# Hybrid layer: top-k sparse attention and retention heads between normalised projections

A Trainium2 kernel in raw Bass, and a series of changes to it. Each change is traced through the code, then its result is given.

The kernel normalises a 512 by 1024 input, projects it in eight chunks, runs top-k masked attention and retention on the parts, gates and mixes them, projects back and normalises the sum with the residual. The tensor engine walks 32 groups of input projection and 8 of output projection in `proj(g, q)`, four quarters of the contraction each, with the attention, index and retention matmuls placed between them by slot number. Operands are split into a high and a low `F32R` part: the scalar engine writes the high parts (`x_hi`, `split_hi`) and the vector engine the low parts (`x_lo`, `split_lo`). Weights pass through three raw slots and a ring of six split slots, PSUM is used as eight named banks, and the sync engine issues the loads and stores. Every order between engines comes from a counted semaphore, such as `xt_done`, `xhi_done`, `xlo_done` and `wlo_done` in the start-up phase.

## The inputs

The reference program's inputs, by name, type and shape:

~~~text
x: float32 [1, 512, 1024]
norm_gain: float32 [1, 1024]
w_in: float32 [1, 1024, 3908]
w_out: float32 [1, 1024, 1024]
final_gain: float32 [1024]
~~~

## The kernel

This version passes the check below. Parts that the changes do not touch are left out, as marked.

~~~python
from contextlib import ExitStack
import numpy as np
import concourse.bass as bass
from concourse import mybir
F32 = mybir.dt.float32
F32R = mybir.dt.float32r
ALU = mybir.AluOpType
ACT = mybir.ActivationFunctionType
P = 128
SEQ, D_MODEL = 512, 1024
MT = SEQ // P
KT = D_MODEL // P
HEADS, HD = 8, 64
ATT_W = HEADS * HD
IDX_HEADS, IDX_DIM = 4, 64
ROPE_HALF = HD // 4 // 2
ROPE_THETA = 500000.0
TOPK = min(256, SEQ // 4)
RH, RQK, RV = 4, 64, 128
RET_THETA = 10000.0
RET_HALF = RQK // 2
EPS = 1e-6
MASKED = -1e30
TAKEN = -3e38
NEVER = -2e38
IDX_W = IDX_HEADS * IDX_DIM + IDX_DIM + IDX_HEADS
BASE = 4 * ATT_W
CHUNKS = [("idx", BASE, IDX_W), ("q", 0, ATT_W), ("k", ATT_W, ATT_W), ("v", 2 * ATT_W, ATT_W),
# ... lines 29 to 32 left out
NCH = len(CHUNKS)
CW = 512
OUT_CH = D_MODEL // CW
KH = KT // 2
KQ = 2
QS = KT // KQ
UNITS = QS * (NCH + OUT_CH)
RAW, RING = 3, 6
GROUPS = NCH * MT
OUT_GROUPS = OUT_CH * MT
C_V, C_RQK, C_RV, C_RG, C_AG = 3, 4, 5, 6, 7
ATT0 = MT * C_RQK
PAIRS = HEADS // 2
STEPS = MT * PAIRS
RET0 = MT * C_RG
TOPK0 = 5
ROUNDS = TOPK // 8
TAB = {}
_at = 0
for _n, _w in (("att_cos", MT * ROPE_HALF), ("att_sin", MT * 2 * ROPE_HALF),
               ("ret_cos", MT * RET_HALF), ("ret_sin", MT * 2 * RET_HALF), ("decay", RH * P),
               ("xi", 2 * P), ("zeta", RH), ("g_chunk", 2), ("causal", P)):
    TAB[_n] = (_at, _at + _w)
    _at += _w
TAB_W = _at
def tables():
    t = np.zeros((P, TAB_W), np.float32)
    def put(name, a):
        lo, hi = TAB[name]
        t[:, lo:hi] = np.asarray(a, np.float32).reshape(P, hi - lo)
    def rope(half, theta):
        inv = np.float32(1.0) / (np.float32(theta) ** (np.arange(half, dtype=np.float32) / np.float32(half)))
        ang = (np.arange(SEQ, dtype=np.float32)[:, None] * inv[None, :]).astype(np.float32).astype(np.float64)
        c = np.cos(ang).reshape(MT, P, half).transpose(1, 0, 2)
        s = np.sin(ang).reshape(MT, P, half).transpose(1, 0, 2)
        return c, np.stack([-s, s], axis=2)
    c, s = rope(ROPE_HALF, ROPE_THETA)
# ... lines 70 to 83 left out
def unit_source(u, w_in, w_out):
    c = u // QS
    if c < NCH:
        _, c0, w = CHUNKS[c]
        src = w_in[0]
    else:
        c0, w, src = CW * (c - NCH), CW, w_out[0]
    k0 = KQ * (u % QS)
    return src[k0 * P:(k0 + KQ) * P, c0:c0 + w].rearrange("(k p) c -> p k c", p=P), w
def splits_at(slot):
    u = QS * (slot // MT + 1)
    return [x for x in {0: [u], 1: [u + 1], 3: [u + 2, u + 3]}.get(slot % MT, []) if x < UNITS]
def steps_before_mix(m):
    return min(STEPS, GROUPS - 2 + m - ATT0)
def block_after(slot):
    s = slot + 1 - ATT0
    return s // PAIRS if 0 <= s < STEPS and s % PAIRS == 0 else None
def rounds_at(slot):
    done = 0
    for g in range(TOPK0, slot + 1):
        n = min(4 if g <= 8 else 3 if g < ATT0 else 2, ROUNDS * (MT - 1) - done)
        done += n
    return range(done - n, done) if slot >= TOPK0 else range(0)
def transposed(g):
    c = g // MT
    if g < 0 or g >= GROUPS or c not in (0, 1, 2, C_RQK):
        return None
    return g if c < 3 else g - MT
def hymba_layer(nc, x, norm_gain, w_in, w_out, final_gain, table, out):
    with ExitStack() as ctx:
        def sb(name, shape, dt=F32):
            return ctx.enter_context(nc.sbuf_tensor(name, shape, dt))
        def sem(name):
            return ctx.enter_context(nc.semaphore(name))
        tab = sb("tab", [P, TAB_W])
        ident_t = sb("ident_t", [P, P])
        ident = ident_t[:, :]
        xT_hi = sb("xT_hi", [P, KT, SEQ], F32R)
        xT_lo = sb("xT_lo", [P, KT, SEQ], F32R)
        w_raw = sb("w_raw", [P, RAW, KQ * CW])
        w_hi = sb("w_hi", [P, RING, KQ * CW], F32R)
        w_lo = sb("w_lo", [P, RING, KQ * CW], F32R)
        with nc.sbuf_tensor("k_stack", [P, HEADS, SEQ], F32R) as k_stack:
            pass
        x_h = sb("x_h", [P, MT, D_MODEL])
        x_in, h_out = x_h, x_h
        qT = sb("qT", [P, PAIRS, SEQ])
        q_hl = sb("q_hl", [P, HEADS, P], F32R)
        q_lh = sb("q_lh", [P, HEADS, P], F32R)
        with nc.sbuf_tensor("idx_stack", [P, IDX_HEADS + 2, SEQ], F32R) as idx_stack:
# ... lines 134 to 138 left out
        kz = sb("kz", [P, MT, RH * RQK])
        zt = sb("zt", [P, 2, CW])
        w_idx = sb("w_idx", [P, MT, IDX_HEADS])
        keys = [None] + [sb(f"keys{b}", [P, (b + 1) * P]) for b in range(1, MT)]
# ... lines 143 to 146 left out
        mix = sb("mix", [P, MT, 2 * ATT_W])
        th = sb("th", [P, CW])
        tmp = sb("tmp", [P, CW])
        rope_a, rope_b = th, tmp
        junk = sb("junk", [P, CW])
        st_sb = sb("st_sb", [P, RH * P])
        state = zt[:, :, :].rearrange("p n (a e) -> p n a e", a=2)
        small = sb("small", [P, 128])
        gain_rows = st_sb[0:KT, 0:P]
        gain = small[:, 0:8]
        ssq, rstd, half_rstd = small[:, 8:12], small[:, 12:16], small[:, 16:20]
        row_max = small[:, 20:22]
        neg_max = small[:, 22:24]
        den = small[:, 24:40].rearrange("p (b h) -> p b h", b=2)
        rden, acoef = small[:, 40:48], small[:, 48:56]
        ret_ms, ret_r, rcoef = small[:, 56:60], small[:, 60:64], small[:, 64:68]
        out_ms, out_ms1, out_rstd = small[:, 68:76], small[:, 76:80], small[:, 80:84]
        minus_half, ms_eps = small[:, 84:88], small[:, 88:92]
        x_again = retT[:, 0:4, :]
        fgain = retT[:, 4:6, :].rearrange("p a c -> p (a c)")
        bank = [ctx.enter_context(nc.psum_tensor(f"bank{i}", [P, 512], F32)) for i in range(8)]
        proj_ps, score_ps, trans_ps, att_ps, mid_ps = bank[0:2], bank[2:4], bank[4:6], bank[6], bank[7]
        idx_ps = bank[2:6]
        tab_in, x_loaded, gain_in = sem("tab_in"), [sem(f"x_in{m}") for m in range(MT)], sem("gain_in")
        raw_in = [sem(f"raw_in{i}") for i in range(RAW)]
        again_in, fgain_in, stored = [sem(f"again_in{i}") for i in range(4)], sem("fgain_in"), sem("stored")
        ident_zero, ident_done = sem("ident_zero"), sem("ident_done")
        gain_t, gain_ok, xt_done, xhi_done, xlo_done = (sem(n) for n in ("gain_t", "gain_ok", "xt_done", "xhi_done", "xlo_done"))
        warmed, sq_even, sq_odd, minus_half_done, rstd_done, hrstd_done = (sem(n) for n in ("warmed", "sq_even", "sq_odd", "minus_half_done", "rstd_done", "hrstd_done"))
        whi_done, wlo_done, w_used, proj_done = sem("whi_done"), sem("wlo_done"), sem("w_used"), sem("proj_done")
        z_done, w_idx_done = sem("z_done"), sem("w_idx_done")
        rope_step, rope_done, t_done, t_evac, qx_done = (sem(n) for n in ("rope_step", "rope_done", "t_done", "t_evac", "qx_done"))
        idx_lo_done, idx_mm, relu_done, score_step, round_step, mask_done = (sem(n) for n in ("idx_lo_done", "idx_mm", "relu_done", "score_step", "round_step", "mask_done"))
        klo_done, q_hi_done, q_lo_done, qk_done, max_done, negmax_done, exp_done = (sem(n) for n in ("klo_done", "q_hi_done", "q_lo_done", "qk_done", "max_done", "negmax_done", "exp_done"))
        pt_done, pt_evac, pv_done, att_step, y_att_psum, att_mixed = (sem(n) for n in ("pt_done", "pt_evac", "pv_done", "att_step", "y_att_psum", "att_mixed"))
        tanh_done, rgate_done, agate_psum = (sem(n) for n in ("tanh_done", "rgate_done", "agate_psum"))
        state_zeroed, st_mm, st_evac, kv_mm, state_step, ret_mm, ret_sq, ret_step, y_ret_psum, ret_mixed = (
            sem(n) for n in ("state_zeroed", "st_mm", "st_evac", "kv_mm", "state_step", "ret_mm", "ret_sq", "ret_step", "y_ret_psum", "ret_mixed"))
        mixT_mm, mixhi_done, mixlo_done = sem("mixT_mm"), sem("mixhi_done"), sem("mixlo_done")
        h_added, h_gained, h_sq, h_step, left_ready, right_ready = (
            sem(n) for n in ("h_added", "h_gained", "h_sq", "h_step", "left_ready", "right_ready"))
        def T(name):
            lo, hi = TAB[name]
            return tab[:, lo:hi]
        def x_ps(m, k):
            return bank[2 + 2 * (m % 3) + k // KH][:, (k % KH) * P:(k % KH + 1) * P]
        block = ctx.enter_context(nc.Block())
        def cols(b):
            return (b + 1) * P
        @block.sync
        def _(sp):
            def load_x(m):
                sp.dma_start(x_in[:, m, :], x[0, m * P:(m + 1) * P, :]).then_inc(x_loaded[m], 16)
            load_x(0)
            sp.dma_start(gain_rows, norm_gain[0].rearrange("(k p) -> k p", p=P)).then_inc(gain_in, 16)
            for u in range(UNITS):
                src, w = unit_source(u, w_in, w_out)
                if u >= RAW:
                    sp.wait_ge(wlo_done, u - RAW + 1)
                dst = w_raw[:, u % RAW, :].rearrange("p (k c) -> p k c", k=KQ)[:, :, 0:w]
                sp.dma_start(dst, src).then_inc(raw_in[u % RAW], 16)
                if u == 0:
                    load_x(1)
                if u == 2:
                    load_x(2)
                    load_x(3)
                    sp.dma_start(tab[:, :], table).then_inc(tab_in, 16)
            sp.wait_ge(ret_mm, MT)
            sp.dma_start(x_again[:, 0, :], x[0, 0:P, 0:CW]).then_inc(again_in[0], 16)
            sp.dma_start(fgain, final_gain.rearrange("(a d) -> a d", a=1).broadcast_to([P, D_MODEL])).then_inc(fgain_in, 16)
            for i in range(1, OUT_GROUPS):
                n, m = i // MT, i % MT
                if i >= 4:
                    sp.wait_ge(h_gained, i - 3)
                    sp.wait_ge(h_sq, i - 3)
                sp.dma_start(x_again[:, i % 4, :], x[0, m * P:(m + 1) * P, n * CW:(n + 1) * CW]).then_inc(again_in[i % 4], 16)
            for m in range(MT):
                for n in range(2):
                    sp.wait_ge(right_ready if n else left_ready, m + 1)
                    sp.dma_start(out[0, m * P:(m + 1) * P, n * CW:(n + 1) * CW],
                                 h_out[:, m, n * CW:(n + 1) * CW]).then_inc(stored, 16)
            sp.wait_ge(stored, 16 * 2 * MT)
        @block.tensor
        def _(pe):
            pe.wait_ge(gain_in, 16)
            pe.wait_ge(ident_done, 1)
            pe.transpose(mid_ps[:, 0:KT], gain_rows, ident[0:KT, 0:KT]).then_inc(gain_t, 1)
            def transpose_x(m):
                pe.wait_ge(x_loaded[m], 16)
                for k in range(KT):
                    if m == MT - 1 and k % KH == 0:
                        pe.wait_ge(xlo_done, k + KH)
                    mm = pe.transpose(x_ps(m, k), x_in[:, m, k * P:(k + 1) * P], ident)
                    if k % KH == KH - 1:
                        mm.then_inc(xt_done, 1)
            transpose_x(0)
            transpose_x(1)
            def proj(g, q):
                c, m = g // MT, g % MT
                u, w = QS * c + q, CHUNKS[c][2] if c < NCH else CW
                if q == 0:
                    if 2 <= g < MT * C_RG + 2:
                        pe.wait_ge(z_done, g - 1)
                    elif MT * C_RG + 2 <= g < MT * C_AG + 2:
                        pe.wait_ge(rgate_done, g - 2 - MT * C_RG + 1)
                    elif MT * C_AG + 2 <= g < GROUPS + 2:
                        pe.wait_ge(agate_psum, g - 2 - MT * C_AG + 1)
                    elif g >= GROUPS + 2:
                        pe.wait_ge(h_added, g - 2 - GROUPS + 1)
                    if g < MT:
                        pe.wait_ge(xlo_done, KT * (g + 1))
                    if g >= GROUPS:
                        pe.wait_ge(mixlo_done, 2 * (m + 1))
                pe.wait_ge(wlo_done, u + 1)
                o = proj_ps[g % 2][:, 0:w]
                hi = w_hi[:, u % RING, :].rearrange("p (k c) -> p k c", k=KQ)
                lo = w_lo[:, u % RING, :].rearrange("p (k c) -> p k c", k=KQ)
                for kk in range(KQ):
                    k = KQ * q + kk
                    xh, xl = (t[:, k, m * P:(m + 1) * P] for t in (xT_hi, xT_lo))
                    first, last = k == 0, k == KT - 1
                    pe.matmul(o, xh, hi[:, kk, 0:w], start=first, stop=False)
                    pe.matmul(o, xh, lo[:, kk, 0:w], start=False, stop=False)
                    mm = pe.matmul(o, xl, hi[:, kk, 0:w], start=False, stop=last)
                if q == QS - 1:
                    mm.then_inc(proj_done, 1)
                elif m == MT - 1:
                    mm.then_inc(w_used, 1)
            def transpose_group(g):
# ... lines 276 to 279 left out
                if i == 0:
                    pe.wait_ge(xlo_done, 3 * KT)
                if i >= 1:
                    pe.wait_ge(t_evac, i)
                    pe.wait_ge(idx_lo_done, min(i, MT))
                if 2 * MT < i <= 3 * MT:
                    pe.wait_ge(klo_done, i - 2 * MT)
                for j in range(3 if g < MT else 4):
                    mm = pe.transpose(mid_ps[:, j * P:(j + 1) * P], zt[:, g % 2, j * P:(j + 1) * P], ident)
                mm.then_inc(t_done, 1)
            def index_logits(b):
                pe.wait_ge(idx_lo_done, b + 1)
                for h in range(IDX_HEADS):
                    n = IDX_HEADS * (b - 1) + h
                    if n >= IDX_HEADS:
                        pe.wait_ge(relu_done, n - IDX_HEADS + 1)
                    else:
                        pe.wait_ge(xlo_done, MT * KT)
                    q, o = idx_q[:, h, b * P:(b + 1) * P], idx_ps[h][:, 0:cols(b)]
                    pe.matmul(o, q, idx_kh[:, 0:cols(b)], start=True, stop=False)
                    pe.matmul(o, q, idx_kl[:, 0:cols(b)], start=False, stop=True).then_inc(idx_mm, 1)
            def values(s):
                b, p = s // PAIRS, s % PAIRS
                if p == 0 and b >= 1:
                    pe.wait_ge(y_att_psum, b)
                for hh in range(2):
                    h = 2 * p + hh
                    pe.wait_ge(pt_evac, 2 * s + hh + 1)
                    for j in range(b + 1):
                        mm = pe.matmul(att_ps[:, h * HD:(h + 1) * HD], probT[:, hh, j * P:(j + 1) * P],
                                       v_att[:, j, h * HD:(h + 1) * HD], start=(j == 0), stop=(j == b))
                mm.then_inc(pv_done, 1)
            def transpose_probs(s):
                b = s // PAIRS
                for hh in range(2):
                    pe.wait_ge(exp_done, 2 * s + hh + 1)
                    if s >= 1:
                        pe.wait_ge(pt_evac, 2 * s + hh - 1)
                    for m in range(MT):
                        if s == steps_before_mix(m):
                            pe.wait_ge(mixlo_done, 2 * m + hh + 1)
                    for j in range(b + 1):
                        mm = pe.transpose(trans_ps[hh][:, j * P:(j + 1) * P], prob[:, hh, j * P:(j + 1) * P], ident)
                    mm.then_inc(pt_done, 1)
            def scores(s):
                b, p = s // PAIRS, s % PAIRS
                pe.wait_ge(klo_done, MT)
                pe.wait_ge(q_lo_done, b + 1)
                for hh in range(2):
                    if s == 0:
                        pe.wait_ge(relu_done, IDX_HEADS * (MT - 1))
                    else:
                        pe.wait_ge(max_done, 2 * s + hh - 1)
                    h, o = 2 * p + hh, score_ps[hh][:, 0:cols(b)]
                    pe.matmul(o, q_hl[:, h, :], k_stack[:, h, 0:cols(b)], start=True, stop=False)
                    pe.matmul(o, q_lh[:, h, :], k_stack[:, h, 0:cols(b)], start=False, stop=True).then_inc(qk_done, 1)
            def ret_scores(n, hh):
                r = slice(64 * hh, 64 * hh + 64)
                if hh:
                    pe.wait_ge(st_mm, 2 * n + 1)
                else:
                    pe.wait_ge(t_evac, 4 * MT)
                    if n >= 1:
                        pe.wait_ge(y_ret_psum, n)
                for h in (hh, hh + 2):
                    mm = pe.matmul(mid_ps[:, h * P:(h + 1) * P], krT[r, h // 2, n * P:(n + 1) * P],
                                   qrT[r, h // 2, n * P:(n + 1) * P], start=True, stop=True)
                mm.then_inc(st_mm, 1)
            def ret_kv(n):
                pe.wait_ge(st_evac, n + 1)
                for h in range(RH):
                    r = 64 * (h % 2)
                    mm = pe.matmul(mid_ps[r:r + 64, (h // 2) * RV:(h // 2 + 1) * RV],
                                   kz[:, n, h * RQK:(h + 1) * RQK], v_ret[:, n, h * RV:(h + 1) * RV],
                                   start=True, stop=True)
                mm.then_inc(kv_mm, 1)
            def ret_out(n):
                pe.wait_ge(st_evac, n + 1)
                pe.wait_ge(state_step, RH * min(n + 1, MT - 1))
                for p in range(2):
                    if n:
                        pe.matmul(mid_ps[:, 2 * p * RV:2 * (p + 1) * RV], qxT[:, p, n * P:(n + 1) * P],
                                  state[:, (n - 1) % 2, p, :], start=True, stop=False)
                    for h in (2 * p, 2 * p + 1):
                        mm = pe.matmul(mid_ps[:, h * RV:(h + 1) * RV], st_sb[:, h * P:(h + 1) * P],
                                       v_ret[:, n, h * RV:(h + 1) * RV], start=(n == 0), stop=(n == 0 or h % 2 == 1))
                mm.then_inc(ret_mm, 1)
            def transpose_mix(m):
                pe.wait_ge(att_mixed, m + 1)
                pe.wait_ge(ret_mixed, m + 1)
                pe.wait_ge(pt_evac, 2 * steps_before_mix(m))
                for half in range(2):
                    if m >= 1:
                        pe.wait_ge(mixlo_done, 2 * (m - 1) + half + 1)
                    for j in range(KH):
                        e = (KH * half + j) * P
                        mm = pe.transpose(trans_ps[half][:, j * P:(j + 1) * P], mix[:, m, e:e + P], ident)
                    mm.then_inc(mixT_mm, 1)
            for g in range(GROUPS + OUT_GROUPS):
                proj(g, 0)
                proj(g, 1)
                if g == 0:
                    pe.wait_ge(gain_ok, 1)
                    transpose_x(2)
                    transpose_x(3)
                if g >= RET0 + 1 and (g - RET0) % 2 == 1 and (g - RET0) // 2 < MT - 1:
                    ret_kv((g - RET0) // 2)
                if 0 <= g - (GROUPS - 1) < MT:
# ... lines 388 to 393 left out
                retention = RET0 <= g < RET0 + 2 * MT
                if retention and (g - RET0) % 2 == 0:
                    ret_scores((g - RET0) // 2, 0)
                if 0 <= g - ATT0 - 2 < STEPS:
                    values(g - ATT0 - 2)
                if retention and (g - RET0) % 2 == 0:
                    ret_scores((g - RET0) // 2, 1)
                if 0 <= g - ATT0 - 1 < STEPS:
                    transpose_probs(g - ATT0 - 1)
                if 0 <= g - ATT0 < STEPS:
                    scores(g - ATT0)
                if retention and (g - RET0) % 2:
                    n = (g - RET0) // 2
                    if n == 1:
# ... lines 408 to 410 left out
        def _(act):
            def split_hi(u):
                w = unit_source(u, w_in, w_out)[1]
                act.wait_ge(raw_in[u % RAW], 16 * (u // RAW + 1))
                if u >= RING:
                    c, q = (u - RING) // QS, (u - RING) % QS
                    if q == QS - 1:
                        act.wait_ge(proj_done, MT * (c + 1))
                    else:
                        act.wait_ge(w_used, (QS - 1) * c + q + 1)
                s, d = (t.rearrange("p (k c) -> p k c", k=KQ)[:, :, 0:w] for t in (w_raw[:, u % RAW, :], w_hi[:, u % RING, :]))
                act.activation(d, s, ACT.Copy).then_inc(whi_done, 1)
            def square_x(m):
                act.wait_ge(x_loaded[m], 16)
                act.activation(mix[:, m, :], x_in[:, m, :], ACT.Square, scale=D_MODEL ** -0.5,
                               accum_out=ssq[:, m:m + 1]).then_inc(sq_even, 1)
            def x_hi(m):
                for k in range(KT):
                    act.wait_ge(xt_done, 2 * m + k // KH + 1)
                    act.activation(xT_hi[:, k, m * P:(m + 1) * P], x_ps(m, k), ACT.Copy,
                                   scale=gain[:, k:k + 1]).then_inc(xhi_done, 1)
            act.wait_ge(ident_done, 1)
            act.activation(junk[:, 0:1], ident[:, 0:1], ACT.Exp).then_inc(warmed, 1)
            act.wait_ge(gain_ok, 1)
            x_hi(0)
            split_hi(0)
            split_hi(1)
            x_hi(1)
            split_hi(2)
            split_hi(3)
            square_x(0)
            square_x(2)
            x_hi(2)
            def project_out(g):
                c, m = g // MT, g % MT
                act.wait_ge(proj_done, g + 1)
                act.wait_ge(hrstd_done, m + 1)
                src = proj_ps[g % 2]
                scale = rstd[:, m:m + 1]
                i = transposed(g)
                if i is not None:
                    if i >= 2:
                        act.wait_ge(t_done, i - 1)
                    w = 5 * IDX_DIM if c == 0 else CW
                    if c == 0:
                        act.activation(w_idx[:, m, :], src[:, w:w + IDX_HEADS], ACT.Copy, scale=scale).then_inc(w_idx_done, 1)
                    act.activation(zt[:, g % 2, 0:w], src[:, 0:w], ACT.Copy, scale=scale).then_inc(z_done, 1)
                elif c in (C_V, C_RV):
                    dst = (v_att if c == C_V else v_ret)[:, m, :]
                    act.activation(dst, src[:, :], ACT.Copy, scale=scale).then_inc(z_done, 1)
                else:
                    i = g - MT * C_RG
                    if i > MT:
                        act.wait_ge(agate_psum, i - MT)
                    elif i:
                        act.wait_ge(rgate_done, i)
                    else:
                        act.wait_ge(rope_done, 4 * MT)
                    act.activation(th[:, :], src[:, :], ACT.Tanh, scale=half_rstd[:, m:m + 1]).then_inc(tanh_done, 1)
            def transposed_out(g):
# ... lines 471 to 473 left out
                c, m = g // MT, g % MT
                t = slice(m * P, (m + 1) * P)
                act.wait_ge(t_done, i + 1)
                if c == 0:
# ... lines 478 to 496 left out
            def relus(b):
                for h in range(IDX_HEADS):
                    n = IDX_HEADS * (b - 1) + h
                    act.wait_ge(idx_mm, n + 1)
                    if b >= 2:
                        act.wait_ge(score_step, 5 * (b - 2) + h + 1)
                    act.activation(work[:, h, 0:cols(b)], idx_ps[h][:, 0:cols(b)], ACT.Relu).then_inc(relu_done, 1)
            def block_q_hi(b):
                if b:
                    act.wait_ge(qk_done, HEADS * b)
                for dst, r in ((q_hl, 0), (q_lh, 64)):
                    for hh in range(2):
                        ins = act.activation(dst[r:r + 64, hh::2, :], qT[64 * hh:64 * hh + 64, :, b * P:(b + 1) * P], ACT.Copy)
                ins.then_inc(q_hi_done, 1)
            def exps(s):
                b, p = s // PAIRS, s % PAIRS
                act.wait_ge(negmax_done, s + 1)
                if p == 0 and b >= 2:
                    act.wait_ge(y_att_psum, b - 1)
                for hh in range(2):
                    pr = prob[:, hh, 0:cols(b)]
                    act.activation(pr, pr, ACT.Exp, bias=neg_max[:, hh:hh + 1], scale=HD ** -0.5,
                                   accum_out=den[:, b % 2, 2 * p + hh:2 * p + hh + 1]).then_inc(exp_done, 1)
            def probT_out(s):
                b = s // PAIRS
                for hh in range(2):
                    act.wait_ge(pt_done, 2 * s + hh + 1)
                    if s >= 1:
                        act.wait_ge(pv_done, s)
                    elif hh == 0:
                        act.wait_ge(score_step, 5 * (MT - 1))
                    act.activation(probT[:, hh, 0:cols(b)], trans_ps[hh][:, 0:cols(b)], ACT.Copy).then_inc(pt_evac, 1)
            def ret_squares(n):
                act.wait_ge(ret_mm, n + 1)
                if n == 0:
                    act.wait_ge(warmed, 1)
                for h in range(RH):
                    if h == 0 and n:
                        act.wait_ge(ret_step, 3 * n)
                        act.wait_ge(ret_sq, RH * n)
                    act.activation(junk[:, h * RV:(h + 1) * RV], mid_ps[:, h * RV:(h + 1) * RV], ACT.Square, scale=RV ** -0.5,
                                   accum_out=ret_ms[:, h:h + 1]).then_inc(ret_sq, 1)
            def mix_hi(m):
                act.wait_ge(proj_done, GROUPS - MT + m + 1)
                for half in range(2):
                    act.wait_ge(mixT_mm, 2 * m + half + 1)
                    act.activation(xT_hi[:, KH * half:KH * (half + 1), m * P:(m + 1) * P],
                                   trans_ps[half][:, :].rearrange("p (k t) -> p k t", k=KH), ACT.Copy).then_inc(mixhi_done, 1)
            for g in range(GROUPS + OUT_GROUPS):
                if g:
                    for u in splits_at(g):
                        split_hi(u)
                if 0 <= g - (GROUPS - 1) < MT:
                    mix_hi(g - (GROUPS - 1))
                transposed_out(g - 2)
                if g < GROUPS:
                    project_out(g)
                if g == 0:
                    x_hi(3)
                    split_hi(QS)
                if MT <= g < 2 * MT - 1:
                    relus(g - MT + 1)
                if 0 <= g - ATT0 - 1 < STEPS:
                    probT_out(g - ATT0 - 1)
                if 0 <= g - ATT0 < STEPS:
                    exps(g - ATT0)
                if RET0 <= g < RET0 + 2 * MT and (g - RET0) % 2 == 1:
                    ret_squares((g - RET0) // 2)
                if block_after(g) is not None:
                    block_q_hi(block_after(g))
                if g >= GROUPS:
# ... lines 568 to 573 left out
                    act.activation(junk[:, :], x_again[:, i % 4, :], ACT.Square,
                                   scale=D_MODEL ** -0.5, accum_out=out_ms[:, i:i + 1]).then_inc(h_sq, 1)
                    if i >= MT:
                        m = i - MT
                        right = h_out[:, m, CW:2 * CW]
                        act.wait_ge(h_gained, i + 1)
                        act.wait_ge(h_step, 2 * m + 2)
                        act.activation(right, right, ACT.Copy, scale=out_rstd[:, m:m + 1]).then_inc(right_ready, 1)
        @block.gpsimd
        def _(pool):
            step = 0
            def xi_times_q(m):
                t = slice(m * P, (m + 1) * P)
                pool.wait_ge(t_evac, 3 * MT + m + 1)
                pool.tensor_tensor(qxT[:, :, t], qrT[:, :, t], T("xi").rearrange("p (a t) -> p a t", a=2),
                                   ALU.mult).then_inc(qx_done, 1)
            def chain(ins):
                nonlocal step
                step += 1
                ins.then_inc(rope_step, 1)
                return step
            def rsqrt(out, ms, eps_at, done, count, more=None):
                n = ms.shape[1]
                if more is None:
                    pool.tensor_scalar(eps_at, ms, EPS, None, ALU.add).then_inc(done, 1)
                else:
                    pool.tensor_scalar(eps_at, ms, more, EPS, ALU.add, ALU.add).then_inc(done, 1)
                pool.wait_ge(done, count + 1)
                pool.tensor_tensor(out, eps_at, minus_half[:, 0:n], ALU.pow).then_inc(done, 1)
                pool.wait_ge(done, count + 2)
            pool.memset(ident, 0.0).then_inc(ident_zero, 1)
            pool.wait_ge(ident_zero, 1)
            pool.affine_select(out=ident, in_=ident, compare_op=ALU.not_equal, fill=1.0, base=0,
                               pattern=[[-1, P]], channel_multiplier=1).then_inc(ident_done, 1)
            pool.memset(minus_half, -0.5).then_inc(minus_half_done, 1)
            pool.wait_ge(minus_half_done, 1)
            def x_rstd(m):
                pool.wait_ge(sq_odd if m % 2 else sq_even, m // 2 + 1)
                c = slice(m, m + 1)
                rsqrt(rstd[:, c], ssq[:, c], ms_eps[:, c], rstd_done, 2 * m)
                pool.tensor_scalar(half_rstd[:, c], rstd[:, c], 0.5, None, ALU.mult).then_inc(hrstd_done, 1)
            for g in range(GROUPS):
# ... lines 616 to 622 left out
                heads = 5 if c == 0 else 8
                half = RET_HALF if ret else ROPE_HALF
                z4 = zt[:, g % 2, 0:heads * HD].rearrange("p (h d) -> p h d", h=heads)
                z = z4[:, :, 0:2 * half].rearrange("p h (s e) -> p h s e", s=2)
                ta = rope_a[:, 0:heads * 2 * half].rearrange("p (h s e) -> p h s e", h=heads, s=2)
                tb = rope_b[:, 0:heads * 2 * half].rearrange("p (h s e) -> p h s e", h=heads, s=2)
                cos = T("ret_cos" if ret else "att_cos")[:, m * half:(m + 1) * half]
                sin = T("ret_sin" if ret else "att_sin")[:, 2 * m * half:2 * (m + 1) * half]
                cos = cos.rearrange("p (h e) -> p h e", h=1).broadcast_to([P, heads, half])
                sin = sin.rearrange("p (h s e) -> p h s e", h=1, s=2)
                pool.wait_ge(tab_in, 16)
                zg = g + 1
                pool.wait_ge(z_done, zg)
                pool.wait_ge(rope_done, i) if i else None
                for s in range(2):
                    chain(pool.tensor_tensor(ta[:, :, s, :], z[:, :, s, :], cos, ALU.mult))
                    last = chain(pool.tensor_tensor(tb[:, :, s, :], z[:, :, 1 - s, :],
                                                    sin[:, :, s, :].broadcast_to([P, heads, half]), ALU.mult))
                pool.wait_ge(rope_step, last)
                add = pool.tensor_tensor(z, ta, tb, ALU.add)
# ... lines 643 to 668 left out
                      out_ms[:, MT + m:MT + m + 1])
        @block.vector
        def _(dve):
            def split_lo(u):
                w = unit_source(u, w_in, w_out)[1]
                dve.wait_ge(whi_done, u + 1)
                s, h, d = (t.rearrange("p (k c) -> p k c", k=KQ)[:, :, 0:w]
                           for t in (w_raw[:, u % RAW, :], w_hi[:, u % RING, :].bitcast(F32), w_lo[:, u % RING, :]))
                dve.tensor_tensor(d, s, h, ALU.subtract).then_inc(wlo_done, 1)
            dve.wait_ge(gain_t, 1)
            dve.tensor_copy(gain, mid_ps[:, 0:KT]).then_inc(gain_ok, 1)
            dve.wait_ge(gain_ok, 1)
            def x_lo(m):
                for k in range(KT):
                    dve.wait_ge(xhi_done, KT * m + KH * (k // KH + 1))
                    t = slice(m * P, (m + 1) * P)
                    dve.scalar_tensor_tensor(out=xT_lo[:, k, t], in0=x_ps(m, k), scalar=gain[:, k:k + 1],
                                             in1=xT_hi[:, k, t].bitcast(F32), op0=ALU.mult,
                                             op1=ALU.subtract).then_inc(xlo_done, 1)
            def square_x(m):
                dve.wait_ge(x_loaded[m], 16)
                dve.tensor_tensor_reduce(out=mix[:, m, :], in0=x_in[:, m, :], in1=x_in[:, m, :], scale=1.0 / D_MODEL,
                                         scalar=0.0, op0=ALU.mult, op1=ALU.add, accum_out=ssq[:, m:m + 1]).then_inc(sq_odd, 1)
            x_lo(0)
            split_lo(0)
            split_lo(1)
            x_lo(1)
            split_lo(2)
            split_lo(3)
            square_x(1)
            x_lo(2)
            square_x(3)
            x_lo(3)
            def index_lo(m):
                t = slice(m * P, (m + 1) * P)
                dve.wait_ge(t_evac, m + 1)
                for hh in range(2):
                    dve.tensor_tensor(idx_q[64:128, hh::2, t], mid_ps[64 * hh:64 * hh + 64, 0:2 * P].rearrange(
                        "p (a t) -> p a t", a=2), idx_q[0:64, hh::2, t].bitcast(F32), ALU.subtract)
                dve.tensor_tensor(idx_kl[:, t], mid_ps[:, 2 * P:3 * P], idx_kh[:, t].bitcast(F32),
                                  ALU.subtract).then_inc(idx_lo_done, 1)
            def key_lo(m):
                t = slice(m * P, (m + 1) * P)
                dve.wait_ge(t_evac, 2 * MT + m + 1)
                for hh in range(2):
                    ins = dve.tensor_tensor(k_stack[64:128, hh::2, t], mid_ps[64 * hh:64 * hh + 64, :].rearrange(
                        "p (a t) -> p a t", a=PAIRS), k_stack[0:64, hh::2, t].bitcast(F32), ALU.subtract)
                ins.then_inc(klo_done, 1)
            def block_q_lo(b):
                dve.wait_ge(q_hi_done, b + 1)
                for dst, r in ((q_hl, 64), (q_lh, 0)):
                    for hh in range(2):
                        upper = (q_hl[0:64, 0::2, :], q_lh[64:128, 1::2, :])[hh]
                        ins = dve.tensor_tensor(dst[r:r + 64, hh::2, :], qT[64 * hh:64 * hh + 64, :, b * P:(b + 1) * P],
                                                upper.bitcast(F32), ALU.subtract)
                ins.then_inc(q_lo_done, 1)
# ... lines 725 to 739 left out
            def topk_round(r):
                b = 1 + r // ROUNDS
                dve.wait_ge(round_step, 2 * r) if r else None
                dve.wait_ge(score_step, 5 * b)
                dve.max(top8[:, :], keys[b][:, :]).then_inc(round_step, 1)
                dve.wait_ge(round_step, 2 * r + 1)
                dve.match_replace(keys[b][:, :], top8[:, :], keys[b][:, :], TAKEN).then_inc(round_step, 1)
                if r % ROUNDS == ROUNDS - 1:
                    dve.wait_ge(round_step, 2 * r + 2)
                    dve.tensor_scalar(keys[b][:, :], keys[b][:, :], NEVER, MASKED, ALU.is_gt, ALU.mult).then_inc(mask_done, 1)
# ... lines 750 to 768 left out
            def gate(g):
                i = g - MT * C_RG
                m, ret = i % MT, i < MT
                dve.wait_ge(tanh_done, i + 1)
                w = slice(ATT_W, 2 * ATT_W) if ret else slice(0, ATT_W)
                straight = ret or m == MT - 1
                if not straight and tmp_read[0]:
# ... lines 776 to 784 left out
            def attention_out(b):
# ... lines 786 to 796 left out
                if b < MT - 1:
                    dve.tensor_tensor(half.rearrange("p (h d) -> p h d", h=HEADS), src, co, ALU.mult).then_inc(y_att_psum, 1)
                else:
                    dve.wait_ge(*tmp_read[0])
                    dve.tensor_tensor(tmp[:, :].rearrange("p (h d) -> p h d", h=HEADS), src, co, ALU.mult).then_inc(y_att_psum, 1)
                    dve.wait_ge(y_att_psum, b + 1)
                    dve.wait_ge(agate_psum, MT)
                    dve.tensor_tensor(half, half, tmp[:, :], ALU.mult).then_inc(att_mixed, 1)
                    tmp_read[0] = (att_mixed, MT)
            def decayed(n):
                dve.wait_ge(st_mm, 2 * n + 2)
                if n:
                    dve.wait_ge(ret_mm, n)
                dve.tensor_tensor(st_sb[:, :], mid_ps[:, :], T("decay"), ALU.mult).then_inc(st_evac, 1)
# ... lines 811 to 829 left out
            def retention_out(n):
# ... lines 831 to 839 left out
                half = mix[:, n, ATT_W:2 * ATT_W]
                dve.tensor_tensor(half, half, tmp[:, :], ALU.mult).then_inc(ret_mixed, 1)
                tmp_read[0] = (ret_mixed, n + 1)
            def mix_lo(m):
                for half in range(2):
                    dve.wait_ge(mixhi_done, 2 * m + half + 1)
                    ks, t = slice(KH * half, KH * (half + 1)), slice(m * P, (m + 1) * P)
                    dve.tensor_tensor(xT_lo[:, ks, t], trans_ps[half][:, :].rearrange("p (k t) -> p k t", k=KH),
                                      xT_hi[:, ks, t].bitcast(F32), ALU.subtract).then_inc(mixlo_done, 1)
            def add_residual(i):
                n, m = i // MT, i % MT
                w = slice(n * CW, (n + 1) * CW)
                h = x_again[:, i % 4, :]
                dve.wait_ge(proj_done, GROUPS + i + 1)
                dve.wait_ge(again_in[i % 4], 16 * (i // 4 + 1))
                dve.tensor_tensor(h, proj_ps[i % 2][:, :], h, ALU.add).then_inc(h_added, 1)
                dve.wait_ge(h_added, i + 1)
                dve.wait_ge(fgain_in, 16)
                if i == 0:
                    dve.wait_ge(qk_done, 2 * STEPS)
                dve.tensor_tensor(h_out[:, m, w], h, fgain[:, w], ALU.mult).then_inc(h_gained, 1)
            def normalise(m):
                dve.wait_ge(h_step, 2 * m + 2)
                w = slice(0, CW)
                dve.tensor_scalar(h_out[:, m, w], h_out[:, m, w], out_rstd[:, m:m + 1], None, ALU.mult).then_inc(left_ready, 1)
# ... lines 865 to 898 left out
_INS = ["x", "norm_gain", "w_in", "w_out", "final_gain"]
def kernel(**inputs):
    import concourse.bacc as bacc
    from concourse.bass_utils import run_bass_kernel_spmd
    nc = bacc.Bacc("TRN2", target_bir_lowering=False, num_devices=1)
    arrays = {n: np.ascontiguousarray(inputs[n]) for n in _INS}
    arrays["table"] = tables()
    args = [nc.dram_tensor(f"in_{n}", a.shape, mybir.dt.from_np(a.dtype), kind="ExternalInput").ap()
            for n, a in arrays.items()]
    out = nc.dram_tensor("out", (1, SEQ, D_MODEL), F32, kind="ExternalOutput").ap()
    hymba_layer(nc, *args, out)
    r = run_bass_kernel_spmd(nc, [{f"in_{n}": a for n, a in arrays.items()}], core_ids=[0])
    return r.results[0]["out"]
~~~

## The check

Each version is built for the chip and then run in the instruction-level simulator with its race detector on. The run must end, and the outputs must be finite and agree with the reference within bounds. A version can fail by a data race (a PSUM bank conflict among them), a semaphore race, a deadlock, NaN or inf, wrong values, a read of memory that it has not written, or a refusal by the build. The simulator fills memory that was never written with NaN and refuses most reads of bytes that still belong to an earlier tile.

## Change 1, to the kernel above

~~~diff
--- before.py
+++ after.py
@@ -47,6 +47,7 @@
 RET0 = MT * C_RG
 TOPK0 = 5
 ROUNDS = TOPK // 8
+WARM_UP = 14
 TAB = {}
 _at = 0
 for _n, _w in (("att_cos", MT * ROPE_HALF), ("att_sin", MT * 2 * ROPE_HALF),
@@ -167,7 +168,7 @@
         bank = [ctx.enter_context(nc.psum_tensor(f"bank{i}", [P, 512], F32)) for i in range(8)]
         proj_ps, score_ps, trans_ps, att_ps, mid_ps = bank[0:2], bank[2:4], bank[4:6], bank[6], bank[7]
         idx_ps = bank[2:6]
-        tab_in, x_loaded, gain_in = sem("tab_in"), [sem(f"x_in{m}") for m in range(MT)], sem("gain_in")
+        x0_left, tab_in, x_loaded, gain_in = sem("x0_left"), sem("tab_in"), [sem(f"x_in{m}") for m in range(MT)], sem("gain_in")
         raw_in = [sem(f"raw_in{i}") for i in range(RAW)]
         again_in, fgain_in, stored = [sem(f"again_in{i}") for i in range(4)], sem("fgain_in"), sem("stored")
         ident_zero, ident_done = sem("ident_zero"), sem("ident_done")
@@ -197,8 +198,9 @@
         def _(sp):
             def load_x(m):
                 sp.dma_start(x_in[:, m, :], x[0, m * P:(m + 1) * P, :]).then_inc(x_loaded[m], 16)
-            load_x(0)
             sp.dma_start(gain_rows, norm_gain[0].rearrange("(k p) -> k p", p=P)).then_inc(gain_in, 16)
+            sp.dma_start(x_in[:, 0, 0:CW], x[0, 0:P, 0:CW]).then_inc(x0_left, 16)
+            sp.dma_start(x_in[:, 0, CW:], x[0, 0:P, CW:]).then_inc(x_loaded[0], 16)
             for u in range(UNITS):
                 src, w = unit_source(u, w_in, w_out)
                 if u >= RAW:
@@ -228,12 +230,16 @@
             sp.wait_ge(stored, 16 * 2 * MT)
         @block.tensor
         def _(pe):
+            pe.wait_ge(ident_done, 1)
+            for i in range(WARM_UP):
+                pe.transpose(proj_ps[0][:, 0:P], ident, ident)
             pe.wait_ge(gain_in, 16)
-            pe.wait_ge(ident_done, 1)
             pe.transpose(mid_ps[:, 0:KT], gain_rows, ident[0:KT, 0:KT]).then_inc(gain_t, 1)
             def transpose_x(m):
-                pe.wait_ge(x_loaded[m], 16)
+                pe.wait_ge(x_loaded[m] if m else x0_left, 16)
                 for k in range(KT):
+                    if m == 0 and k == KH:
+                        pe.wait_ge(x_loaded[0], 16)
                     if m == MT - 1 and k % KH == 0:
                         pe.wait_ge(xlo_done, k + KH)
                     mm = pe.transpose(x_ps(m, k), x_in[:, m, k * P:(k + 1) * P], ident)
@@ -253,10 +259,10 @@
                         pe.wait_ge(agate_psum, g - 2 - MT * C_AG + 1)
                     elif g >= GROUPS + 2:
                         pe.wait_ge(h_added, g - 2 - GROUPS + 1)
-                    if g < MT:
-                        pe.wait_ge(xlo_done, KT * (g + 1))
                     if g >= GROUPS:
                         pe.wait_ge(mixlo_done, 2 * (m + 1))
+                if g < MT and q % 2 == 0:
+                    pe.wait_ge(xlo_done, KT * g + KQ * (q + 2))
                 pe.wait_ge(wlo_done, u + 1)
                 o = proj_ps[g % 2][:, 0:w]
                 hi = w_hi[:, u % RING, :].rearrange("p (k c) -> p k c", k=KQ)
@@ -422,25 +428,29 @@
                 act.activation(d, s, ACT.Copy).then_inc(whi_done, 1)
             def square_x(m):
                 act.wait_ge(x_loaded[m], 16)
+                if m == 0:
+                    act.wait_ge(x0_left, 16)
                 act.activation(mix[:, m, :], x_in[:, m, :], ACT.Square, scale=D_MODEL ** -0.5,
                                accum_out=ssq[:, m:m + 1]).then_inc(sq_even, 1)
-            def x_hi(m):
-                for k in range(KT):
+            def x_hi(m, half):
+                for k in range(KH * half, KH * (half + 1)):
                     act.wait_ge(xt_done, 2 * m + k // KH + 1)
                     act.activation(xT_hi[:, k, m * P:(m + 1) * P], x_ps(m, k), ACT.Copy,
                                    scale=gain[:, k:k + 1]).then_inc(xhi_done, 1)
             act.wait_ge(ident_done, 1)
             act.activation(junk[:, 0:1], ident[:, 0:1], ACT.Exp).then_inc(warmed, 1)
             act.wait_ge(gain_ok, 1)
-            x_hi(0)
+            x_hi(0, 0)
             split_hi(0)
-            split_hi(1)
-            x_hi(1)
-            split_hi(2)
-            split_hi(3)
+            x_hi(0, 1)
+            for u in range(1, QS):
+                split_hi(u)
+            x_hi(1, 0)
+            x_hi(1, 1)
             square_x(0)
             square_x(2)
-            x_hi(2)
+            x_hi(2, 0)
+            x_hi(2, 1)
             def project_out(g):
                 c, m = g // MT, g % MT
                 act.wait_ge(proj_done, g + 1)
@@ -552,7 +562,8 @@
                 if g < GROUPS:
                     project_out(g)
                 if g == 0:
-                    x_hi(3)
+                    x_hi(3, 0)
+                    x_hi(3, 1)
                     split_hi(QS)
                 if MT <= g < 2 * MT - 1:
                     relus(g - MT + 1)
~~~

The change loads the first block of `x_in` as two halves under `x0_left` and `x_loaded[0]`, adds warm-up transposes into `proj_ps[0]`, reorders `x_hi` and `split_hi` on the scalar engine, and halves the `xlo_done` wait in `proj`. Two things are to be checked: whether every `x_in` read waits for the half it touches, and whether `proj` reads only `xT_hi` and `xT_lo` columns covered by its `xlo_done` count.

`x0_left` gets its 16 from the one transfer into columns 0–511 of `x_in` block 0, and `x_loaded[0]` its 16 from the one into columns 512–1023. `transpose_x(0)` waits for `x0_left`, reads slices k = 0–3, and waits for `x_loaded[0]` at `k == KH`, before column 512. The other reader of block 0, the scalar engine's `square_x(0)`, waits for both; the vector engine calls `square_x` for 1 and 3 only. Every read follows its half.

`x_lo` adds one to `xlo_done` per slice, eight per block, in order, and waits for `xhi_done` of that half first. For g < `MT`, `proj(g, q)` reads slices 2q and 2q+1 of block g. The wait at q = 0 is 8g + 4, slices 0–3, which serves q = 0 and 1; at q = 2 it is 8g + 8. Both tensors are covered.

The new scalar order closes no circle: `split_hi(3)` needs load u = 3, which waits for `wlo_done` 1. `split_lo(0)` needs `x_hi(0, 1)` ahead of it, and that precedes `split_hi(3)`. The warm-up transposes stand behind the wait for `ident_done`, and the first matmul of `proj(0, 0)` has `start=True`, so it overwrites the columns of `proj_ps[0]` that they wrote.

Verdict: it passes the check.

Result: the version passed the check.

## Change 2, on top of change 1

~~~diff
--- before.py
+++ after.py
@@ -230,16 +230,12 @@
             sp.wait_ge(stored, 16 * 2 * MT)
         @block.tensor
         def _(pe):
+            pe.wait_ge(gain_in, 16)
             pe.wait_ge(ident_done, 1)
-            for i in range(WARM_UP):
-                pe.transpose(proj_ps[0][:, 0:P], ident, ident)
-            pe.wait_ge(gain_in, 16)
             pe.transpose(mid_ps[:, 0:KT], gain_rows, ident[0:KT, 0:KT]).then_inc(gain_t, 1)
             def transpose_x(m):
-                pe.wait_ge(x_loaded[m] if m else x0_left, 16)
+                pe.wait_ge(x_loaded[m], 16)
                 for k in range(KT):
-                    if m == 0 and k == KH:
-                        pe.wait_ge(x_loaded[0], 16)
                     if m == MT - 1 and k % KH == 0:
                         pe.wait_ge(xlo_done, k + KH)
                     mm = pe.transpose(x_ps(m, k), x_in[:, m, k * P:(k + 1) * P], ident)
@@ -689,8 +685,8 @@
             dve.wait_ge(gain_t, 1)
             dve.tensor_copy(gain, mid_ps[:, 0:KT]).then_inc(gain_ok, 1)
             dve.wait_ge(gain_ok, 1)
-            def x_lo(m):
-                for k in range(KT):
+            def x_lo(m, half):
+                for k in range(KH * half, KH * (half + 1)):
                     dve.wait_ge(xhi_done, KT * m + KH * (k // KH + 1))
                     t = slice(m * P, (m + 1) * P)
                     dve.scalar_tensor_tensor(out=xT_lo[:, k, t], in0=x_ps(m, k), scalar=gain[:, k:k + 1],
@@ -700,16 +696,19 @@
                 dve.wait_ge(x_loaded[m], 16)
                 dve.tensor_tensor_reduce(out=mix[:, m, :], in0=x_in[:, m, :], in1=x_in[:, m, :], scale=1.0 / D_MODEL,
                                          scalar=0.0, op0=ALU.mult, op1=ALU.add, accum_out=ssq[:, m:m + 1]).then_inc(sq_odd, 1)
-            x_lo(0)
+            x_lo(0, 0)
             split_lo(0)
-            split_lo(1)
-            x_lo(1)
-            split_lo(2)
-            split_lo(3)
+            x_lo(0, 1)
+            for u in range(1, QS):
+                split_lo(u)
+            x_lo(1, 0)
+            x_lo(1, 1)
             square_x(1)
-            x_lo(2)
+            x_lo(2, 0)
+            x_lo(2, 1)
             square_x(3)
-            x_lo(3)
+            x_lo(3, 0)
+            x_lo(3, 1)
             def index_lo(m):
                 t = slice(m * P, (m + 1) * P)
                 dve.wait_ge(t_evac, m + 1)
~~~

The change removes the warm-up transposes, makes `transpose_x(0)` wait on `x_loaded[0]` alone, and splits `x_lo` into halves interleaved with `split_lo`. Two things are to be checked: whether the read of `x_in[:, 0, 0:CW]` in `transpose_x(0)` is ordered after the transfer that increments `x0_left`, and whether the new order of `x_lo` and `split_lo` meets that of `x_hi` and `split_hi` without a circular wait.

The sync engine issues the transfer into `x_in[:, 0, 0:CW]` and then the one into `x_in[:, 0, CW:]`, and `transpose_x(0)` waits only for the second. Both sides of both transfers have 128 as slowest dimension, so each runs on all 16 DMA engines of one queue row. The Trainium skill, "DMA: Bandwidth & Descriptors", says each engine consumes its ring in order and its semaphore increment lands only after every earlier write from that engine. All 16 increments of `x_loaded[0]` thus follow every engine's share of the left half, and the read is ordered.

Scalar and vector engine now walk one sequence: block 0 first half, unit 0, block 0 second half, units 1–3, block 1. `x_lo(0, 0)` needs `xhi_done` 4, `split_lo(0)` needs `whi_done` 1, `x_lo(0, 1)` needs 8; each is met by the matching scalar step.

Back towards the scalar engine, `split_hi(3)` needs load u = 3, which waits for `wlo_done` 1. That comes from `split_lo(0)`, which needs only scalar steps before `split_hi(3)`. No wait is circular.

Verdict: it passes the check.

Result: the version passed the check.

## Change 3, on top of change 2

~~~diff
--- before.py
+++ after.py
@@ -168,7 +168,7 @@
         bank = [ctx.enter_context(nc.psum_tensor(f"bank{i}", [P, 512], F32)) for i in range(8)]
         proj_ps, score_ps, trans_ps, att_ps, mid_ps = bank[0:2], bank[2:4], bank[4:6], bank[6], bank[7]
         idx_ps = bank[2:6]
-        x0_left, tab_in, x_loaded, gain_in = sem("x0_left"), sem("tab_in"), [sem(f"x_in{m}") for m in range(MT)], sem("gain_in")
+        tab_in, x_loaded, gain_in = sem("tab_in"), [sem(f"x_in{m}") for m in range(MT)], sem("gain_in")
         raw_in = [sem(f"raw_in{i}") for i in range(RAW)]
         again_in, fgain_in, stored = [sem(f"again_in{i}") for i in range(4)], sem("fgain_in"), sem("stored")
         ident_zero, ident_done = sem("ident_zero"), sem("ident_done")
@@ -197,10 +197,11 @@
         @block.sync
         def _(sp):
             def load_x(m):
-                sp.dma_start(x_in[:, m, :], x[0, m * P:(m + 1) * P, :]).then_inc(x_loaded[m], 16)
+                for h in range(2 if m == 0 else 1):
+                    w = slice(h * CW, (h + 1) * CW) if m == 0 else slice(0, D_MODEL)
+                    sp.dma_start(x_in[:, m, w], x[0, m * P:(m + 1) * P, w]).then_inc(x_loaded[m], 16)
             sp.dma_start(gain_rows, norm_gain[0].rearrange("(k p) -> k p", p=P)).then_inc(gain_in, 16)
-            sp.dma_start(x_in[:, 0, 0:CW], x[0, 0:P, 0:CW]).then_inc(x0_left, 16)
-            sp.dma_start(x_in[:, 0, CW:], x[0, 0:P, CW:]).then_inc(x_loaded[0], 16)
+            load_x(0)
             for u in range(UNITS):
                 src, w = unit_source(u, w_in, w_out)
                 if u >= RAW:
@@ -230,12 +231,16 @@
             sp.wait_ge(stored, 16 * 2 * MT)
         @block.tensor
         def _(pe):
+            pe.wait_ge(ident_done, 1)
+            for i in range(WARM_UP):
+                pe.transpose(proj_ps[0][:, 0:P], ident, ident)
             pe.wait_ge(gain_in, 16)
-            pe.wait_ge(ident_done, 1)
             pe.transpose(mid_ps[:, 0:KT], gain_rows, ident[0:KT, 0:KT]).then_inc(gain_t, 1)
             def transpose_x(m):
                 pe.wait_ge(x_loaded[m], 16)
                 for k in range(KT):
+                    if m == 0 and k == KH:
+                        pe.wait_ge(x_loaded[m], 32)
                     if m == MT - 1 and k % KH == 0:
                         pe.wait_ge(xlo_done, k + KH)
                     mm = pe.transpose(x_ps(m, k), x_in[:, m, k * P:(k + 1) * P], ident)
@@ -423,9 +428,7 @@
                 s, d = (t.rearrange("p (k c) -> p k c", k=KQ)[:, :, 0:w] for t in (w_raw[:, u % RAW, :], w_hi[:, u % RING, :]))
                 act.activation(d, s, ACT.Copy).then_inc(whi_done, 1)
             def square_x(m):
-                act.wait_ge(x_loaded[m], 16)
-                if m == 0:
-                    act.wait_ge(x0_left, 16)
+                act.wait_ge(x_loaded[m], 16 if m else 32)
                 act.activation(mix[:, m, :], x_in[:, m, :], ACT.Square, scale=D_MODEL ** -0.5,
                                accum_out=ssq[:, m:m + 1]).then_inc(sq_even, 1)
             def x_hi(m, half):
~~~

The change drops `x0_left`, lets both half loads of the first `x_in` block increment `x_loaded[0]`, with waits at 16 and 32, and restores the warm-up transposes. Two things are to be checked: whether `x_loaded[0]` reaching 16 in `transpose_x(0)` implies that the left half has landed, and whether the warm-up writes to `proj_ps[0]` leave the accumulation that `proj(0, 0)` starts there unaffected.

For m = 0, `load_x` issues two transfers, columns 0–511 and 512–1023, with no wait between them, and both carry `.then_inc(x_loaded[m], 16)`. Each covers 128 partitions, so each runs on 16 DMA engines and delivers its 16 as sixteen separate steps of one. `transpose_x(0)` opens with `pe.wait_ge(x_loaded[m], 16)` and then reads slices 0–3, all of them in the left half.

The semaphore climbs to 32, and 16 is a sum that both transfers can fill. If eight engines have finished their shares of both halves, the count is 16 while the other eight still owe theirs of the left half. The Trainium skill, "DMA: Bandwidth & Descriptors", describes this: two transfers in flight on one semaphore let a wait pass before the first has landed. The waits for 32 are sound, but the one on the tensor engine stands after four transposes.

The warm-up writes `proj_ps[0]` on the tensor engine itself, and `proj(0, 0)` starts there with `start=True`, so that place holds. The wait for 16 does not identify the left half, and the transposes may read columns not yet loaded.

Verdict: it fails with a semaphore race.

Result: the version failed with a semaphore race.

~~~text
SemaphoreRace: PE (I-191) waits for semaphore $101 x_in0 >= 16, which can be met by SP (I-53) (incremented it to 16) and also by SP (I-54) (incremented it to 32): on hardware the wait may pass after either.
~~~

## Change 4, to the kernel above

~~~diff
--- before.py
+++ after.py
@@ -253,10 +253,10 @@
                         pe.wait_ge(agate_psum, g - 2 - MT * C_AG + 1)
                     elif g >= GROUPS + 2:
                         pe.wait_ge(h_added, g - 2 - GROUPS + 1)
-                    if g < MT:
-                        pe.wait_ge(xlo_done, KT * (g + 1))
                     if g >= GROUPS:
                         pe.wait_ge(mixlo_done, 2 * (m + 1))
+                if g < MT and q % 2 == 0:
+                    pe.wait_ge(xlo_done, KT * g + KQ * (q + 2))
                 pe.wait_ge(wlo_done, u + 1)
                 o = proj_ps[g % 2][:, 0:w]
                 hi = w_hi[:, u % RING, :].rearrange("p (k c) -> p k c", k=KQ)
~~~

The change replaces the single `xlo_done` wait at the start of each of the first `MT` projections with one wait before each half of the contraction. Two things are to be checked: whether `KT * g + KQ * (q + 2)` covers every `xT_hi` and `xT_lo` slice read before the next wait, and whether `transpose_x(2)` and `transpose_x(3)` overwrite only banks whose readers have finished.

For g < `MT`, `proj(g, q)` reads slices 2q and 2q+1 of block g, and `x_lo` adds eight to `xlo_done` per block, one per slice in order. At q = 0 the wait is 8g + 4: slices 0–3, the reads of q = 0 and q = 1. At q = 2 it is 8g + 8, the rest. Each `x_lo` step has waited for `xhi_done` of its half, so `xT_hi` is covered with `xT_lo`. No new count exceeds the removed `KT * (g + 1)`, so no wait becomes harder to meet.

`transpose_x(2)` and `transpose_x(3)` follow `proj(0, 1)`, when the projection has waited for 4 only. Block 2 goes to banks 6 and 7. Bank 6 has had no access; bank 7 is `mid_ps`, read once by `dve.tensor_copy`, and `pe.wait_ge(gain_ok, 1)` follows that copy.

Block 3 goes to banks 2 and 3, where block 0 lay. `transpose_x(3)` itself waits for `xlo_done` 4 before bank 2 and 8 before bank 3. Those counts close the vector reads of each bank, which came after its four scalar reads.

Verdict: it passes the check.

Result: the version passed the check.

## Change 5, on top of change 2

~~~diff
--- before.py
+++ after.py
@@ -230,12 +230,16 @@
             sp.wait_ge(stored, 16 * 2 * MT)
         @block.tensor
         def _(pe):
+            pe.wait_ge(ident_done, 1)
+            for i in range(WARM_UP):
+                pe.transpose(proj_ps[0][:, 0:P], ident, ident)
             pe.wait_ge(gain_in, 16)
-            pe.wait_ge(ident_done, 1)
             pe.transpose(mid_ps[:, 0:KT], gain_rows, ident[0:KT, 0:KT]).then_inc(gain_t, 1)
             def transpose_x(m):
-                pe.wait_ge(x_loaded[m], 16)
+                pe.wait_ge(x_loaded[m] if m else x0_left, 16)
                 for k in range(KT):
+                    if m == 0 and k == KH:
+                        pe.wait_ge(x_loaded[0], 16)
                     if m == MT - 1 and k % KH == 0:
                         pe.wait_ge(xlo_done, k + KH)
                     mm = pe.transpose(x_ps(m, k), x_in[:, m, k * P:(k + 1) * P], ident)
@@ -255,10 +259,10 @@
                         pe.wait_ge(agate_psum, g - 2 - MT * C_AG + 1)
                     elif g >= GROUPS + 2:
                         pe.wait_ge(h_added, g - 2 - GROUPS + 1)
+                    if g < MT:
+                        pe.wait_ge(xlo_done, KT * (g + 1))
                     if g >= GROUPS:
                         pe.wait_ge(mixlo_done, 2 * (m + 1))
-                if g < MT and q % 2 == 0:
-                    pe.wait_ge(xlo_done, KT * g + KQ * (q + 2))
                 pe.wait_ge(wlo_done, u + 1)
                 o = proj_ps[g % 2][:, 0:w]
                 hi = w_hi[:, u % RING, :].rearrange("p (k c) -> p k c", k=KQ)
~~~

The change restores the warm-up transposes and the separate waits on `x0_left` and `x_loaded[0]`, and returns `proj` to one full-block `xlo_done` wait at `q == 0`. Two things are to be checked: whether `transpose_x(0)` reads each half of `x_in` only after its own semaphore, and whether `proj` waiting for `KT * (g + 1)` can always be satisfied under the interleaved `x_lo` and `split_lo` order.

`transpose_x(0)` waits for `x0_left` at 16, which only the transfer into columns 0–511 raises, and reads slices 0–3, exactly those columns. At `k == KH`, before slice 4 at column 512, it waits for `x_loaded[0]` at 16, which only the transfer of columns 512–1023 raises. Each half is read after its own semaphore.

`proj` now asks for 8, 16, 24 and 32 at q = 0. Before `proj(0, 0)` the tensor engine has issued blocks 0 and 1, so `xt_done` reaches 4. The scalar steps through `x_hi(1, 1)` need no projection: ring waits start at u = 6, and `split_hi(3)` needs load u = 3, held only for `wlo_done` 1 from `split_lo(0)`. The vector engine follows in the same order, so 8 and 16 arrive.

The count 24 needs `x_hi(2, 1)`, fed by `transpose_x(2)` after `proj(0, 1)`. The count 32 needs `x_hi(3, 1)`, which the scalar engine issues after `project_out(0)`, hence after `proj(0, 3)`; `transpose_x(3)` asks for 4 and 8 only. Both precede the groups that wait for them.

Verdict: it passes the check.

Result: the version passed the check.

## Change 6, to the kernel above

~~~diff
--- before.py
+++ after.py
@@ -101,7 +101,7 @@
 def rounds_at(slot):
     done = 0
     for g in range(TOPK0, slot + 1):
-        n = min(4 if g <= 8 else 3 if g < ATT0 else 2, ROUNDS * (MT - 1) - done)
+        n = min(4 if g <= 8 else 3 if g <= 12 else 2, ROUNDS * (MT - 1) - done)
         done += n
     return range(done - n, done) if slot >= TOPK0 else range(0)
 def transposed(g):
@@ -167,7 +167,7 @@
         bank = [ctx.enter_context(nc.psum_tensor(f"bank{i}", [P, 512], F32)) for i in range(8)]
         proj_ps, score_ps, trans_ps, att_ps, mid_ps = bank[0:2], bank[2:4], bank[4:6], bank[6], bank[7]
         idx_ps = bank[2:6]
-        tab_in, x_loaded, gain_in = sem("tab_in"), [sem(f"x_in{m}") for m in range(MT)], sem("gain_in")
+        warm_up_zero, x0_left, tab_in, x_loaded, gain_in = sem("warm_up_zero"), sem("x0_left"), sem("tab_in"), [sem(f"x_in{m}") for m in range(MT)], sem("gain_in")
         raw_in = [sem(f"raw_in{i}") for i in range(RAW)]
         again_in, fgain_in, stored = [sem(f"again_in{i}") for i in range(4)], sem("fgain_in"), sem("stored")
         ident_zero, ident_done = sem("ident_zero"), sem("ident_done")
~~~

The change ends the three-round slots of `rounds_at` after slot 12, so later top-k rounds spread over more slots, and declares the semaphores `warm_up_zero` and `x0_left` without using them. Two things are to be checked: whether each block's last `topk_round` still precedes the first use of its mask in `keys`, and whether all `ROUNDS * (MT - 1)` rounds are still issued once and in order.

`TOPK` is 128, so `ROUNDS` is 16 and there are 48 rounds, 16 for each of blocks 1 to 3. Slots 5–8 take four rounds each, 16 in all, which ends block 1 in slot 8. Slots 9–12 take three each, reaching 28, and from slot 13 two each: 30 after slot 13, 32 after slot 14, 48 after slot 22. Block 2 ends in slot 14 and block 3 in slot 22.

`scores(g - ATT0)` with `ATT0` 16 and `PAIRS` 4 opens block b at slot 16 + 4b: 20, 24 and 28. A block's mask has no scores to act on before its slot, and 8, 14 and 22 lie ahead of these. `topk_round` builds the mask only after `round_step` 2r + 2, so after its last replacement.

Each slot returns `range(done - n, done)`, and `done` continues from the slot before, so the ranges abut from 0 to 48. The `min` against `48 - done` gives zero from slot 23 on. Every round is issued once and in order; the two added semaphores have no wait or increment.

Verdict: it passes the check.

Result: the version passed the check.

## Change 7, on top of change 2

~~~diff
--- before.py
+++ after.py
@@ -230,12 +230,16 @@
             sp.wait_ge(stored, 16 * 2 * MT)
         @block.tensor
         def _(pe):
+            pe.wait_ge(ident_done, 1)
+            for i in range(WARM_UP):
+                pe.transpose(proj_ps[0][:, 0:P], ident, ident)
             pe.wait_ge(gain_in, 16)
-            pe.wait_ge(ident_done, 1)
             pe.transpose(mid_ps[:, 0:KT], gain_rows, ident[0:KT, 0:KT]).then_inc(gain_t, 1)
             def transpose_x(m):
-                pe.wait_ge(x_loaded[m], 16)
+                pe.wait_ge(x_loaded[m] if m else x0_left, 16)
                 for k in range(KT):
+                    if m == 0 and k == KH:
+                        pe.wait_ge(x_loaded[0], 16)
                     if m == MT - 1 and k % KH == 0:
                         pe.wait_ge(xlo_done, k + KH)
                     mm = pe.transpose(x_ps(m, k), x_in[:, m, k * P:(k + 1) * P], ident)
~~~

The change restores the warm-up transposes into `proj_ps[0]` and makes `transpose_x(0)` wait on `x0_left` for its left half and `x_loaded[0]` for its right. Two things are to be checked: whether the two waits in `transpose_x(0)` cover exactly the `x_in` columns transposed after each, and whether the warm-up transposes read a finished `ident` and leave nothing in `proj_ps[0]` that `proj(0, 0)` accumulates onto.

Columns 0–511 of `x_in` block 0 arrive under `x0_left`, columns 512–1023 under `x_loaded[0]`, each raised to 16 by one transfer. `transpose_x(0)` waits for `x0_left` and transposes slices k = 0–3, which end at column 511. At k = 4 it waits for `x_loaded[0]` and transposes slices 4–7, columns 512–1023. Each wait covers exactly the columns behind it.

`ident_done` is raised by `pool.affine_select`, which stands behind `pool.wait_ge(ident_zero, 1)` for the `memset`. The tensor engine waits for `ident_done` before the first of the 14 warm-up transposes, so they read a finished identity.

They write columns 0–127 of bank 0. `proj(0, 0)` follows on the same engine, and its first matmul has k = 0, so `start=first` is true. The Trainium skill, "PSUM — Partial Sum Buffer", says such a matmul clears the written bits of the bank over its quadrants and overwrites its output. That output is columns 0–323, which include the warm-up's, and the scalar engine reads bank 0 only after `proj_done` 1. Nothing of the warm-up enters the sum.

Verdict: it passes the check.

Result: the version passed the check.
